# A change to a kernel

A Trainium2 kernel in raw Bass. Each change is traced through the code before it is run; then its result is given, and at the end why.

## The inputs

From the reference program:

~~~python
D_MODEL = 1024
BATCH = 1
SEQ = 256
DEPTH = 2
CTX_LEN = 256
GRID_W = 64
N_MOD = 9
NORM_EPS = 1e-6
D_FF = 2816
ATTN_HEADS = 8
ATTN_KV_HEADS = 2
ATTN_GROUP = ATTN_HEADS // ATTN_KV_HEADS
ATTN_HEAD_DIM = 128
WINDOW = 128
ATTN_BLOCK = 128
ROPE_THETA = 10000.0
GLA_HEADS = 4
GLA_KEY_DIM = 128
GLA_VALUE_DIM = 256
GLA_GATE_RANK = 16
GLA_GATE_TEMP = 16.0
GLA_CHUNK = 64
ATTN_Q_W = ATTN_HEADS * ATTN_HEAD_DIM
ATTN_KV_W = ATTN_KV_HEADS * ATTN_HEAD_DIM
GLA_K_W = GLA_HEADS * GLA_KEY_DIM
GLA_V_W = GLA_HEADS * GLA_VALUE_DIM
CTX_SIDE_COLS = (ATTN_KV_W, ATTN_KV_W, GLA_K_W, GLA_V_W, GLA_GATE_RANK, GLA_GATE_RANK)
QUERY_SIDE_COLS = (ATTN_Q_W, GLA_K_W, GLA_V_W, D_MODEL, D_MODEL)
N_CTX_SIDE = sum(CTX_SIDE_COLS)
IN_COLS = N_CTX_SIDE + sum(QUERY_SIDE_COLS)
kernel_name = 'hybrid_flow_backbone_block'
_drawn_inputs = setup_inputs
def setup_inputs(seed: int = 0) -> dict:
    key = jax.random.key(seed)
    ks = jax.random.split(key, 24)
    f32 = jnp.float32
    def nrm(k, shape, scale):
        return jax.random.normal(k, shape, f32) * scale
    return {
        'x': nrm(ks[0], (BATCH, SEQ, D_MODEL), 1.0),
        'c': nrm(ks[1], (BATCH, D_MODEL), 1.0),
        'ctx': nrm(ks[2], (BATCH, CTX_LEN, D_MODEL), 1.0),
        'c_ctx': nrm(ks[3], (D_MODEL,), 1.0),
        'w_mod': nrm(ks[4], (DEPTH, D_MODEL, N_MOD * D_MODEL), 0.5 * D_MODEL ** -0.5),
        'b_mod': nrm(ks[5], (DEPTH, N_MOD * D_MODEL), 0.02),
        'norm_w': 1.0 + nrm(ks[6], (DEPTH, 3, D_MODEL), 0.02),
        'ffn1_w13': nrm(ks[7], (DEPTH, D_MODEL, 2 * D_FF), D_MODEL ** -0.5),
        'ffn1_w2': nrm(ks[8], (DEPTH, D_FF, D_MODEL), D_FF ** -0.5),
        'ffn2_w13': nrm(ks[9], (DEPTH, D_MODEL, 2 * D_FF), D_MODEL ** -0.5),
        'ffn2_w2': nrm(ks[10], (DEPTH, D_FF, D_MODEL), D_FF ** -0.5),
        'w_in': nrm(ks[11], (DEPTH, D_MODEL, IN_COLS), D_MODEL ** -0.5),
        'q_norm_w': 1.0 + nrm(ks[12], (DEPTH, ATTN_HEAD_DIM), 0.02),
        'k_norm_w': 1.0 + nrm(ks[13], (DEPTH, ATTN_HEAD_DIM), 0.02),
        'attn_sink': nrm(ks[14], (DEPTH, ATTN_HEADS), 0.5),
        'gla_gate_w_fwd': nrm(ks[15], (DEPTH, GLA_GATE_RANK, GLA_K_W), GLA_GATE_RANK ** -0.5),
        'gla_gate_b_fwd': nrm(ks[16], (DEPTH, GLA_K_W), 0.1),
        'gla_gate_w_bwd': nrm(ks[17], (DEPTH, GLA_GATE_RANK, GLA_K_W), GLA_GATE_RANK ** -0.5),
        'gla_gate_b_bwd': nrm(ks[18], (DEPTH, GLA_K_W), 0.1),
        'gla_norm_w': 1.0 + nrm(ks[19], (DEPTH, GLA_VALUE_DIM), 0.02),
        'w_branch_attn': nrm(ks[20], (DEPTH, ATTN_Q_W, D_MODEL), ATTN_Q_W ** -0.5),
        'w_branch_gla': nrm(ks[21], (DEPTH, GLA_V_W, D_MODEL), GLA_V_W ** -0.5),
        'w_out': nrm(ks[22], (DEPTH, D_MODEL, D_MODEL), D_MODEL ** -0.5),
    }
def setup_inputs(seed=0):
    import zlib
    import numpy as np
    out = dict(_drawn_inputs(seed))
    spreads = {}
    factors = {'norm_w': 6.308,
     'q_norm_w': 8.0,
     'k_norm_w': 8.0,
     'attn_sink': 8.0,
     'gla_gate_w_fwd': 2.927,
     'gla_gate_b_fwd': 8.0,
     'gla_gate_w_bwd': 2.771,
     'gla_gate_b_bwd': 8.0,
     'gla_norm_w': 8.0}
    for name, (base, spread) in spreads.items():
        noise = np.random.default_rng([zlib.crc32(name.encode()), seed]).standard_normal(out[name].shape)
        drawn = base * np.exp(spread * noise) if base else spread * noise
        out[name] = jnp.asarray(drawn.astype(out[name].dtype))
    for name, factor in factors.items():
        out[name] = (out[name] * factor).astype(out[name].dtype)
    return out
~~~

## The kernel

This version passes the check below. Parts that the changes do not touch are left out, as marked.

~~~python
from contextlib import ExitStack
import numpy as np
import concourse.bass as bass
import concourse.mybir as mybir
F32 = mybir.dt.float32
F32R = mybir.dt.float32r
U8 = mybir.dt.uint8
ALU = mybir.AluOpType
ACT = mybir.ActivationFunctionType
AX = mybir.AxisListType
P = 128
D = 1024
LN_EXP = "natural_log_exp_and_others"
KT = D // P
S = 256
T2 = 2 * S
NTB = T2 // P
DEPTH = 2
N_MOD = 9
# ... lines 20 to 26 left out
SCALE = P ** -0.5
# ... lines 28 to 31 left out
UW = 256
UN = KT * UW
COL = dict(ak=0, av=256, gk=512, gv=1024, lr=2048, aq=2080, gq=3104, gr=3616, ga=4640, gg=5664)
LEVELS = [64, 32, 16, 8, 4, 2, 1]
MW = 2048
MOD_Q = 4
MOD_M = 32
MODS = DEPTH * N_MOD
FIRST_MODS = MW // D
MODS_IN_FFN = [(2, 6), (8, 4), (12, 5), (17, 1)]
LAST_MOD = MODS - 1
X_ONLY = N_MOD + 5
def schedule():
    start, n = {}, 0
    def take(name, count):
        nonlocal n
        start[name] = n
        n += count
# ... lines 50 to 61 left out
    return start
START = schedule()
N_UNITS = START["end"]
def mod_pieces(k):
# ... lines 66 to 72 stand in the diff
def mod_ends(k):
    return {f: FIRST_MODS + pieces[-1] // KT for f, pieces in mod_pieces(k).items() if pieces[-1] % KT == KT - 1}
def hybrid_backbone(nc, a, out):
    ctx = ExitStack()
    with ctx:
        def sb(name, shape, dt=F32, stack=ctx):
            return stack.enter_context(nc.sbuf_tensor(name, shape, dt))
        def sem(name):
            return ctx.enter_context(nc.semaphore(name))
        PS = ctx.enter_context(nc.psum_tensor("PS", [P, 8, 512], F32))
        xT = sb("xT", [P, KT, T2])
        hH = sb("hH", [P, KT, T2], F32R)
        hL = sb("hL", [P, KT, T2], F32R)
# ... lines 86 to 88 left out
        mraw = sb("mraw", [P, 2, MW])
        mod = sb("mod", [P, DEPTH * N_MOD * KT, 2])
        bmodT = sb("bmodT", [P, DEPTH * N_MOD * KT])
        nwT = sb("nwT", [P, DEPTH * 3 * KT])
# ... lines 93 to 99 stand in the diff
        ropeC = sb("ropeC", [P, S])
        ropeS = sb("ropeS", [P, S])
        amask = sb("amask", [P, 2, P])
        lmask = sb("lmask", [P, len(LEVELS), P], U8)
# ... lines 104 to 109 left out
        mrow = sb("mrow", [P, MW // MOD_Q])
# ... lines 111 to 115 left out
        with ExitStack() as r:
            xin = sb("xin", [P, NTB, D], stack=r)
# ... lines 118 to 178 left out
        mraw_in = [sem("mraw_in0"), sem("mraw_in1")]
# ... lines 180 to 183 left out
        first_half = sem("first_half")
        first_row = sem("first_row")
        first_t = sem("first_t")
# ... lines 187 to 193 stand in the diff
        cst_zero = sem("cst_zero")
        mod_row = sem("mod_row")
        mod_t = sem("mod_t")
        coefg_ready = sem("coefg_ready")
        mod_done = sem("mod_done")
# ... lines 199 to 315 left out
        def first_buf(kt):
            return (mraw, mfirst_a, mfirst_b, mfirst_b)[kt // 2][:, kt % 2 + (2 if kt // 2 == 3 else 0), :]
# ... lines 318 to 323 left out
        def mod_buf(p):
            return mraw[:, 0, p % 2 * D:(p % 2 + 1) * D]
        gate = mraw[:].rearrange("p a b -> p (a b)").rearrange("p (k t) -> p k t", k=KT)
        GATE_STEPS = [[[(3, 0, KT)], [(4, 0, 4)], [(4, 4, KT)], [(5, 0, 3)], [(5, 3, KT)], [(6, 0, KT)], [(7, 0, KT)], []],
                      [[(3, 0, KT), (4, 0, KT)]] + [[(t, 0, KT)] for t in (5, 6, 7)]]
        LR_SET = [5, 2]
# ... lines 330 to 335 stand in the diff
        FULL = [KT, 0, 6, 0, 0, 0, 0]
        WAIT_C = [None, 4, 6, 4, 4, None]
        def sum_bank(n, c):
# ... lines 339 to 341 left out
        def halves(n):
            cs = range(norm_tokens(n) // S)
            return [(kt, c) for kt in range(FULL[n]) for c in cs] + [(kt, c) for c in cs for kt in range(FULL[n], KT)]
# ... lines 345 to 357 left out
        PAIR_OF = {START[("ffn_in", k)] + f: (f % 2, GROUPS * k + f // 2 + 1) for k in range(2 * DEPTH) for f in range(FT)}
        block = ctx.enter_context(nc.Block())
        @block.sync
        def _(sp):
            sp.dma_start(rows[0:16, 2, :], a["cond_rows"]).then_inc(rows_in, 16)
            sp.dma_start(ident[:], a["c_ident"]).then_inc(ident_in, 16)
            sp.dma_start(xin[:, 0:2, :], a["x"][0].rearrange("(t p) d -> p t d", p=P)).then_inc(x_in, 16)
            sp.dma_start(xin[:, 2:4, :], a["ctx"][0].rearrange("(t p) d -> p t d", p=P)).then_inc(x_in, 16)
            def load(n, view, shape=KT):
                if n >= 2:
                    sp.wait_ge(lo_ready, 2 * n - 2)
                dst = raw[:, n % 2, :].rearrange("p (k c) -> p k c", k=shape)
                sp.dma_start(dst, view).then_inc(raw_in[n % 2], 16)
            def load_pair(n, f, view):
                if n >= 2:
                    sp.wait_ge(lo_ready, 2 * n - 2)
                dst = raw[:, n % 2, :].rearrange("p (k e c) -> p e k c", k=KT, e=2)
                sp.dma_start(dst[:, 0], view[:, :, f * P:(f + 1) * P]).then_inc(raw_in[n % 2], 16)
                sp.dma_start(dst[:, 1], view[:, :, D_FF + f * P:D_FF + (f + 1) * P]).then_inc(gate_in[f % 2], 16)
            def load_first(kt, part):
                src = a["w_mod"][0][kt * P:(kt + 1) * P, 0:MW].rearrange("p (v e c) -> p e v c", v=2, e=2)[:, part]
                sp.dma_start(first_view(kt, part), src).then_inc(mfirst_in[part][kt], 16)
            def load_mod(p):
                (l, j), kt = divmod(FIRST_MODS + p // KT, N_MOD), p % KT
                if p == KT * (MODS_IN_FFN[1][0] - FIRST_MODS):
                    sp.wait_ge(br_done, 2 * KT)
                if p == KT * (LAST_MOD - FIRST_MODS):
                    sp.wait_ge(br_done, 4 * KT)
                if p < 2:
                    sp.wait_ge(mod_mm, p + 1)
                else:
                    sp.wait_ge(mod_acc, 2 * (p - 1))
                sp.dma_start(mod_buf(p), a["w_mod"][l][kt * P:(kt + 1) * P, j * D:(j + 1) * D]).then_inc(mraw_in[p % 2], 16)
            for kt in range(KT):
                load_first(kt, 0)
            for f in range(2):
                load_pair(START[("ffn_in", 0)] + f, f, w13_d[0])
# ... lines 395 to 400 stand in the diff
            def load_gates(l):
                sp.wait_ge(gw_zero, 1)
                if l:
                    sp.wait_ge(lg_done, GH * l)
                sp.dma_start(gw[0:RANK, 0, :], a["gla_gate_w_fwd"][l]).then_inc(gw_in, 16)
                sp.dma_start(gw[RANK:2 * RANK, 1, :], a["gla_gate_w_bwd"][l]).then_inc(gw_in, 16)
            for k in range(2 * DEPTH):
                l = k // 2
                if k % 2 == 1:
                    n = START[("attn_proj", l)]
                    cols = [COL["av"], COL["ak"]] + [COL["aq"] + j * UW for j in range(4)]
                    for j, c in enumerate(cols):
                        load(n + j, win_d[l][:, :, c:c + UW])
                    n = START[("gate_a", l)]
                    for i in range(4):
                        load(n + i, win_d[l][:, :, COL["ga"] + i * UW:COL["ga"] + (i + 1) * UW])
                    load_gates(l)
                    n = START[("gla_proj", l)]
                    def load_in(n, c):
                        load(n, win_d[l][:, :, c:c + UW])
                    sp.wait_ge(lo_ready, 2 * n - 2)
                    sp.dma_start(low_rank(raw, n % 2), win_d[l][:, :, COL["lr"]:COL["lr"] + 2 * RANK]).then_inc(raw_in[n % 2], 16)
# ... lines 423 to 445 left out
                for f in range(FT + 2):
# ... lines 447 to 451 left out
                    if k == 3 and f == 3:
                        sp.wait_ge(m_ready, DEPTH * KT)
                        sp.dma_start(bias_row, a["b_mod"][DEPTH - 1][(N_MOD - 1) * D:N_MOD * D].rearrange("(q c) -> q c", q=4)
                                     .partition_broadcast(P)).then_inc(brow_in, 16)
                    if f >= 2:
                        for p in pieces.get(f if k == 3 else f - 2, ()):
# ... lines 458 to 460 left out
            for b in range(4):
                tok, own = b // 2, slice(b % 2 * 512, (b % 2 + 1) * 512)
                sp.wait_ge(out_ready, b + 1)
                sp.dma_start(out[0][tok * P:(tok + 1) * P, own], xout[:, tok, own]).then_inc(out_in_dram, 16)
            sp.wait_ge(out_in_dram, 16 * 4)
        @block.gpsimd
        def _(pool):
            nc.gpsimd.memset(epsc[:, 0:1], EPS)
# ... lines 469 to 479 stand in the diff
                for d, at in ((0, P - 1), (1, 0)):
                    b = b2[:, d, :].rearrange("p (n m) -> p n m", m=P)
                    ins = nc.gpsimd.tensor_tensor(
                        dq[:, 0, d, :].rearrange("p (n m) -> p n m", m=P),
                        b[:, :, at:at + 1].to_broadcast([P, NTB, P]), b, ALU.subtract)
                ins.then_inc(lv_diff, 1)
                for v, m in enumerate(LEVELS):
# ... lines 487 to 493 left out
                    fm = bv[:, 0, :, 0, m - 1:m].to_broadcast([P, nb, m])
                    bm = bv[:, 1, :, 1, 0:1].to_broadcast([P, nb, m])
# ... lines 496 to 499 left out
            def add_squares(n):
                pool.wait_ge(xn_done, norm_at(n, KT - 1, 0))
                for kt in range(1, ADDED):
# ... lines 503 to 505 left out
                    nc.gpsimd.tensor_tensor(sq[:, 0, S:T2], sq[:, 0, S:T2], sq[:, kt, S:T2], ALU.add).then_inc(sq_add_c, 1)
# ... lines 507 to 513 left out
        def _(act):
# ... lines 515 to 522 left out
            def prep(n, rows=False, only=None):
# ... lines 524 to 528 left out
                for e in range(2) if only is None else (only,):
                    if e and n in PAIR_OF:
                        f, count = PAIR_OF[n]
                        act.wait_ge(gate_in[f], 16 * count)
# ... lines 533 to 542 left out
            def norm(n):
# ... lines 544 to 555 left out
                def log(c):
                    own = slice(c * S, (c + 1) * S)
                    act.wait_ge(ss_done, 2 * n + c + 1)
                    nc.scalar.activation(rstd[:, own], PS[:, sum_bank(n, c), own], ACT.Ln, bias=epsc[:, 0:1], scale=1.0 / D).then_inc(ln_done, 1)
                def root(c):
                    own = slice(c * S, (c + 1) * S)
                    act.wait_ge(ln_done, 2 * n + c + 1)
                    nc.scalar.activation(rstd[:, own], rstd[:, own], ACT.Exp, scale=-0.5).then_inc(rstd_done, 1)
                def high(kt, c):
                    own = slice(c * S, (c + 1) * S)
                    shift = mod[:, (N_MOD * l + 3 * j) * KT + kt, c:c + 1]
                    if n == 0:
                        act.wait_ge(xn_done, first_at(kt, c))
                        nc.scalar.copy(hH[:, kt, own], sq[:, kt, own]).then_inc(h_hi, 1)
                        return
                    act.wait_ge(xn_done, norm_at(n, kt, c))
                    nc.scalar.activation(hH[:, kt, own], sq[:, kt, own], ACT.Identity, bias=shift).then_inc(h_hi, 1)
# ... lines 573 to 595 left out
                if n:
                    prep(second, only=0)
                    for kt in range(WAIT_C[n] + 1, KT):
                        square(n, kt, 1)
                    prep(second, only=1)
                    log(1)
# ... lines 602 to 607 stand in the diff
                n = START[("ffn_in", k)]
                for i in range(GROUPS):
# ... lines 610 to 615 stand in the diff
                    nc.scalar.activation(sg[:, 0, 0:T], PS[:, 0, 0:T], ACT.Silu).then_inc(silu_done, 1)
                    prep(u + 2, rows=i == GROUPS - 1)
# ... lines 618 to 623 stand in the diff
                    nc.scalar.copy(hidH[:, 2 * i:2 * i + 2, 0:T], sg[:, :, 0:T]).then_inc(hid_hi, 1)
                n = START[("ffn_out", k)]
                for g in range(GROUPS):
# ... lines 627 to 629 left out
            def attn_proj(l):
                n = START[("attn_proj", l)]
                act.wait_ge(half_done, 2 * (n + 1))
                for b in (0, 2):
                    nc.scalar.copy(vH[:, b:b + 2, :], PS[:, 2 * b:2 * b + 2, 0:UW]).then_inc(v_hi, 1)
# ... lines 635 to 640 left out
                def rsq(j):
                    for e, (t, T) in enumerate(qk_tiles(l, j)):
# ... lines 643 to 645 left out
                        nc.scalar.activation(qrs[:, e, 0:T], PS[:, 6 + e, 0:T], ACT.Ln, bias=epsc[:, 0:1], scale=1.0 / P).then_inc(qk_ln, 1)
                    for e, (t, T) in enumerate(qk_tiles(l, j)):
                        act.wait_ge(qk_ln, t + 1)
                        nc.scalar.activation(qrs[:, e, 0:T], qrs[:, e, 0:T], ACT.Exp, scale=-0.5).then_inc(qk_rs, 1)
# ... lines 650 to 670 left out
            def gate_copy(l, t, bank):
                T = qtokens(l)
                act.wait_ge(half_done, 2 * START[("gate_a", l)] + t + 1)
                if t == 0:
                    act.wait_ge(mod_sum, sum(MODS_IN_FFN[2 * l]) - FIRST_MODS)
                nc.scalar.copy(gate[:, t, 0:T], PS[:, bank, 0:T]).then_inc(ga_raw, 1)
            def exps(l, i):
# ... lines 678 to 681 left out
                for e in range(2):
                    act.wait_ge(at_nm, 2 * (A0 + i) + e + 1)
                    for g in (2 * e, 2 * e + 1):
                        nc.scalar.activation(prob[:, g, 0:nkb * P], PS[:, g, 0:nkb * P], ACT.Exp, bias=small[:, 8 + g:9 + g],
                                             scale=SCALE, accum_out=small[:, 16 + g:17 + g])
# ... lines 687 to 739 left out
            def decay(l, h):
# ... lines 741 to 748 left out
                nc.scalar.activation(b2[:], b2[:], ACT.Exp, scale=-1.0).then_inc(lg_exp, 1)
                act.wait_ge(lg_exp, q + 1)
                nc.scalar.activation(b2[:], b2[:], ACT.Ln, bias=epsc[:, 1:2]).then_inc(lg_ln, 1)
            def gla_head(l, h, n):
# ... lines 753 to 766 left out
                def level_exp(i):
                    act.wait_ge(lv_diff, 8 * q + i + 1)
                    nc.scalar.activation(level_buf(l, i), level_buf(l, i), ACT.Exp, scale=1.0 / TEMP).then_inc(lv_exp, 1)
# ... lines 770 to 777 left out
                nc.scalar.activation(dq[:, 0, :, :], dq[:, 0, :, :], ACT.Exp, scale=1.0 / TEMP).then_inc(lv_exp, 1)
# ... lines 779 to 781 left out
                nc.scalar.activation(A[:, 0:T], PS[:, 5, 0:T], ACT.Copy, scale=2.0).then_inc(diag_ready, 1)
# ... lines 783 to 804 left out
                nc.scalar.activation(dq[:, 0, :, 0:T], b2[:, :, 0:T], ACT.Exp, scale=1.0 / TEMP).then_inc(lv_exp, 1)
# ... lines 806 to 816 left out
                nc.scalar.activation(small[:, 36:36 + nb], small[:, 32:32 + nb], ACT.Ln, bias=epsc[:, 0:1], scale=1.0 / DV).then_inc(o_ln, 1)
                act.wait_ge(o_ln, q + 1)
                nc.scalar.activation(small[:, 40:40 + nb], small[:, 36:36 + nb], ACT.Exp, scale=-0.5).then_inc(o_rs, 1)
# ... lines 820 to 834 left out
            def gla(l):
# ... lines 836 to 838 left out
                for pr in range(2):
                    for z in range(2):
# ... lines 841 to 852 left out
                        nc.scalar.activation(gkq[:, :, z, 0:T], PS[:, 2 * z:2 * z + 2, 0:T], ACT.Copy,
                                             scale=1.0 if z == 0 else SCALE).then_inc(kq_ready, 1)
# ... lines 855 to 877 left out
        def _(dve):
# ... lines 879 to 886 left out
            nc.vector.tensor_copy(bmodT[:, 0:72], PS[:, 5, 0:72])
            nc.vector.tensor_copy(bmodT[:, 72:144], PS[:, 5, 128:200])
            dve.wait_ge(vec_t, 2)
            nc.vector.tensor_copy(nwT[:], PS[:, 6, 0:48])
            nc.vector.tensor_copy(vecT[:], PS[:, 6, 64:88]).then_inc(vec_ready, 1)
            for kt in range(KT):
# ... lines 893 to 903 stand in the diff
                        ins = nc.vector.tensor_scalar(mod_sums(c), mod_buf(p), by, None, ALU.mult)
                    else:
                        dve.wait_ge(mod_acc, 2 * (p - 1) + c + 1)
                        ins = nc.vector.scalar_tensor_tensor(mod_sums(c), mod_buf(p), by, mod_sums(c), ALU.mult, ALU.add)
                    ins.then_inc(mod_acc, 2 // len(cs))
            def first_rows(part):
                w = MW // MOD_Q // 2
                if part == 0:
                    dve.wait_ge(first_half, KT)
                    nc.vector.tensor_copy(mrow[:, 0:w], PS[:, 4, 0:w]).then_inc(first_row, 1)
                else:
                    dve.wait_ge(mod_mm, KT)
                    nc.vector.tensor_copy(mrow[:, w:2 * w], PS[:, 4, w:2 * w]).then_inc(mod_row, 1)
            def first_columns(part):
                if part == 0:
                    dve.wait_ge(first_t, 1)
                else:
                    dve.wait_ge(mod_t, 1)
                own = [t[:, 0:2 * KT].rearrange("p (q e j) -> p e j q", q=2, e=2)[:, part]
                       for t in (mod[:, :, 0], mod[:, :, 1], bmodT)]
                for c in range(2):
                    ins = nc.vector.tensor_tensor(own[c], PS[:, 5, part * UW:(part + 1) * UW].rearrange(
                        "p (q j z) -> p j q z", j=MOD_Q, z=MOD_M)[:, :, :, c], own[2], ALU.add)
                ins.then_inc(mod_done, 1)
            def first_coefs(part):
                dve.wait_ge(mod_done, part + 1)
                own = slice(part * HALF, (part + 1) * HALF)
                nw = nwT[:, own].unsqueeze(2).to_broadcast([P, HALF, 2])
                nc.vector.scalar_tensor_tensor(coefA[:, own, :], mod[:, KT + part * HALF:KT + (part + 1) * HALF, :], 1.0, nw,
                                               ALU.add, ALU.mult).then_inc(coef_ready, 1)
            def first_scaled(c, k0, k1):
                own = slice(c * S, (c + 1) * S)
# ... lines 936 to 939 left out
            def first_norm(c, part, also=None):
                own = slice(c * S, (c + 1) * S)
                dve.wait_ge(coef_ready, part + 1)
                dve.wait_ge(xr_done, FIRST_SCALED[part][c])
                def whole(kt):
                    nc.vector.tensor_scalar(sq[:, kt, own], sq[:, kt, own], coefA[:, kt, c:c + 1], mod[:, kt, c:c + 1],
                                            ALU.mult, ALU.add).then_inc(xn_done, 1)
                def low(kt):
                    dve.wait_ge(h_hi, first_at(kt, c))
                    nc.vector.tensor_tensor(hL[:, kt, own], sq[:, kt, own], hH[:, kt, own].bitcast(F32), ALU.subtract).then_inc(h_ready, 1)
                for kt in range(part * HALF, (part + 1) * HALF, 2):
                    whole(kt)
                    whole(kt + 1)
                    low(kt)
                    low(kt + 1)
# ... lines 955 to 973 stand in the diff
            first_columns(0)
            first_coefs(0)
            first_norm(0, 0, lambda: prep(0, only=1))
# ... lines 977 to 985 left out
            def modcol(l, j):
                return mod[:, (N_MOD * l + j) * KT:(N_MOD * l + j + 1) * KT, :]
            def norm_coefs(n):
                l, j = divmod(n, 3)
                dve.wait_ge(mod_done, MODS_FOR_NORM[n])
                nw = nwT[:, n * KT:(n + 1) * KT].unsqueeze(2).to_broadcast([P, KT, 2])
                nc.vector.scalar_tensor_tensor(coefA[:], modcol(l, 3 * j + 1), 1.0, nw, ALU.add, ALU.mult).then_inc(coef_ready, 1)
            def norm(n):
# ... lines 994 to 1000 left out
                def low(kt, c):
                    own = slice(c * S, (c + 1) * S)
                    dve.wait_ge(h_hi, norm_at(n, kt, c))
                    nc.vector.scalar_tensor_tensor(hL[:, kt, own], sq[:, kt, own], shift[:, kt, c:c + 1],
                                                   hH[:, kt, own].bitcast(F32), ALU.add, ALU.subtract).then_inc(h_ready, 1)
# ... lines 1006 to 1028 left out
            def gate_coefs(n):
                l, j = divmod(n, 3)
                dve.wait_ge(mod_done, MODS_FOR_GATE[n])
                nc.vector.tensor_scalar(coefG[:], modcol(l, 3 * j + 2), 1.0 if j == 1 else 0.5, None, ALU.mult).then_inc(coefg_ready, 1)
            def residual(n, kt, c):
# ... lines 1034 to 1050 left out
                own = slice(c * S, (c + 1) * S)
                nc.vector.scalar_tensor_tensor(xT[:, kt, own], PS[:, kt, own], coefG[:, kt, c:c + 1], xT[:, kt, own],
                                               ALU.mult, ALU.add).then_inc(x_ready, 1)
            def add_squares(n, kt, c=None):
# ... lines 1055 to 1057 left out
                if at:
                    dve.wait_ge(sq_add, at)
                nc.vector.tensor_tensor(sq[:, 0, a0:a1], sq[:, 0, a0:a1], sq[:, kt, a0:a1], ALU.add).then_inc(sq_add, 1)
            def ffn(k):
# ... lines 1062 to 1071 stand in the diff
                        mod_row_gate()
                for i in range(GROUPS):
                    u, g = n + 2 * i, g0 + i
                    if i:
# ... lines 1076 to 1103 left out
            def attn_proj(l):
# ... lines 1105 to 1117 left out
                def rotate(j):
# ... lines 1119 to 1122 left out
                    for e, (t, T) in enumerate(qk_tiles(l, j)):
                        dve.wait_ge(qk_parts, t + 1)
                        nc.vector.tensor_tensor(qn[:, e, 0:S], qt[:, e, 0, :], qt[:, e, 1, :], ALU.add).then_inc(qk_rot, 1)
# ... lines 1126 to 1147 left out
            def maxima(l, i):
                A0, (kv, qb) = set0[l], SETS[l][i]
                k0, nkb = keys(qb)
                for e in range(2):
                    done, two = 2 * (A0 + i) + e, slice(2 * e, 2 * e + 2)
                    dve.wait_ge(at_score, done + 1)
                    if qb < 2:
                        other = PS[:, two, (1 - qb) * P:(2 - qb) * P]
                        nc.vector.tensor_tensor(other, other, amask[:, qb:qb + 1, :].to_broadcast([P, 2, P]), ALU.add).then_inc(at_masked, 1)
                        dve.wait_ge(at_masked, 2 * masked(l, i) + e + 1)
                    nc.vector.tensor_reduce(small[:, two], PS[:, two, 0:nkb * P], AX.X, ALU.max).then_inc(at_max, 1)
# ... lines 1159 to 1166 left out
            def scale(l, i):
                A0, (kv, qb) = set0[l], SETS[l][i]
                k0, nkb = keys(qb)
                for e in range(2):
                    done, den = 2 * (A0 + i) + e, small[:, 28 + 2 * e:30 + 2 * e]
                    dve.wait_ge(at_exp, done + 1)
                    nc.vector.tensor_tensor(den, small[:, 16 + 2 * e:18 + 2 * e], small[:, 24 + 2 * e:26 + 2 * e], ALU.add).then_inc(at_den, 1)
# ... lines 1174 to 1212 left out
            def branch_g(l):
# ... lines 1214 to 1218 left out
                for t in range(KT):
# ... lines 1220 to 1225 left out
                    nc.vector.tensor_tensor(merged[:, t, 0:T], merged[:, t, 0:T], mpart[:, t % 2, 0:T], ALU.add).then_inc(br_done, 1)
# ... lines 1227 to 1231 left out
            def decay_min(l, h):
                q = GH * l + h
                dve.wait_ge(lg_done, q + 1)
                for d, at in ((0, BIAS_F), (1, BIAS_B)):
                    nc.vector.tensor_scalar(dq[:, 0, d, :], PS[:, 4 + d, :], vecT[:, at + GH * l + h:at + GH * l + h + 1], 0.0,
                                            ALU.add, ALU.min).then_inc(lg_min, 1)
# ... lines 1238 to 1248 left out
            def gla_head(l, h, n):
# ... lines 1250 to 1264 left out
                def state(which):
# ... lines 1266 to 1272 left out
                    nc.vector.scalar_tensor_tensor(st[:, which, :], st[:, which - 1, :], dec[:, d, blk:blk + 1], src,
                                                   ALU.mult, ALU.add).then_inc(st_step, 1)
# ... lines 1275 to 1389 left out
            for l in range(DEPTH):
                if l:
                    norm(3 * l)
                if l == 0:
# ... lines 1394 to 1396 left out
                    nc.vector.tensor_copy(lmask[:], lmask_f[:]).then_inc(lmask_ready, 1)
# ... lines 1398 to 1406 left out
            dve.wait_ge(mod_done, MODS)
            dve.wait_ge(xtok_done, 2)
            for b in range(4):
# ... lines 1410 to 1415 left out
                nc.vector.tensor_tensor(o, o, x_tok[tok][:, q:q + 2, :], ALU.add).then_inc(out_ready, 1)
        @block.tensor
        def _(pe):
            mm = nc.tensor.matmul
# ... lines 1420 to 1425 left out
            def unit_cols(n, bank, rh, rl, T, tiles=2, step=1, between=None):
                wh, wl = weights(n % 2)
                for m in range(tiles):
                    pe.wait_ge(lo_ready, 2 * n + (m if tiles == 2 else 1) + 1)
                    for kt in range(KT):
                        ins = mm3(PS[:, bank + m * step, 0:T], wh[:, kt, m * P:(m + 1) * P], wl[:, kt, m * P:(m + 1) * P],
                                  rh[:, kt, 0:T], rl[:, kt, 0:T], kt == 0, kt == KT - 1)
                        if between and kt % 2 == 1 and kt < KT - 1:
                            between.pop(0)()
                    ins.then_inc(half_done, 3 - tiles)
                    if between and m == 0 and tiles == 2:
                        between.pop(0)()
# ... lines 1438 to 1464 left out
            def first_two(norm, step, bank, way):
                n, cs = next_units(norm)[0], norm_tokens(norm) // S
# ... lines 1467 to 1504 left out
            def unit_rows(n, bank, between=None):
                pe.wait_ge(lo_ready, 2 * n + 2)
                wh, wl = weights(n % 2)
                for b in range(NTB):
# ... lines 1509 to 1514 left out
                    if between and b < NTB - 1:
                        between.pop(0)()
                ins.then_inc(half_done, 2)
                for step in between or ():
                    step()
            def first_piece(kt, part):
                w = MW // MOD_Q // 2
# ... lines 1522 to 1524 left out
                for j in range(MOD_Q):
                    ins = mm(PS[j * MOD_M:(j + 1) * MOD_M, 4, part * w:(part + 1) * w].rearrange("m (v c) -> m v c", v=2), cst[:, kt, :],
                             first_view(kt, part)[:, :, j * P:(j + 1) * P], start=kt == 0, stop=kt == KT - 1)
                ins.then_inc(mod_mm if part else first_half, 1)
            def first_turn(part):
                if part == 0:
                    pe.wait_ge(first_row, 1)
                else:
                    pe.wait_ge(mod_row, 1)
                    pe.wait_ge(mod_done, 1)
                for q in (2 * part, 2 * part + 1):
# ... lines 1536 to 1552 stand in the diff
                for e in range(2):
                    ins = mm(PS[:, 4 + e, :], ones[:], mod_sums(0)[:, e * 512:(e + 1) * 512], start=True, stop=True)
# ... lines 1555 to 1566 stand in the diff
            nc.tensor.transpose(PS[:, 5, 128:200], rows[0:72, 1, :], ident[0:72, 0:72]).then_inc(vec_t, 1)
            nc.tensor.transpose(PS[:, 6, 0:48], rows[0:48, 3, :], ident[0:48, 0:48])
            nc.tensor.transpose(PS[:, 6, 64:88], rows[64:88, 3, :], ident[64:88, 64:88]).then_inc(vec_t, 1)
            nc.tensor.transpose(PS[:, 7, 0:16], rows[0:16, 2, :], ident[0:16, 0:16]).then_inc(vec_t, 1)
# ... lines 1571 to 1573 left out
            for kt in range(KT):
                for t in range(NTB):
                    ins = nc.tensor.transpose(PS[:, kt, t * P:(t + 1) * P], xin[:, t, kt * P:(kt + 1) * P], ident[:])
                ins.then_inc(x_t, 1)
            def sums(n, c, tiles=None):
                own = slice(c * S, (c + 1) * S)
                if n:
                    pe.wait_ge(x_ready, half_at(n, sum_bank(n, c), norm_tokens(n) // S - 1))
                for kt in tiles or (0, KT - 2, KT - 1):
# ... lines 1583 to 1588 left out
                    ins = mm(PS[:, sum_bank(n, c), own], ones[:], sq[:, kt, own], start=kt == 0, stop=kt == KT - 1)
# ... lines 1590 to 1600 left out
            def ffn(k):
                T, g0 = tokens(k), GROUPS * k
                n, ends = START[("ffn_in", k)], mod_ends(k)
                if k == 0:
                    first_units()
                else:
# ... lines 1607 to 1619 stand in the diff
                    wh = WH[:, (n + g) % 2, :].rearrange("p (k c) -> p k c", k=2)
                    wl = WL[:, (n + g) % 2, :].rearrange("p (k c) -> p k c", k=2)
                    return mm3(PS[:, m, a0:a1], wh[:, e, m * P:(m + 1) * P], wl[:, e, m * P:(m + 1) * P],
                               hidH[:, f, a0:a1], hidL[:, f, a0:a1], f == 0, f == FT - 1, a0 > 0)
                def down_rows(g, e, b):
                    f, tok, own = 2 * g + e, slice(b // 2 * P, (b // 2 + 1) * P), slice(b % 2 * 512, (b % 2 + 1) * 512)
                    wh = WH[:, (n + g) % 2, :].rearrange("p (k c) -> p k c", k=2)[:, e, own]
                    wl = WL[:, (n + g) % 2, :].rearrange("p (k c) -> p k c", k=2)[:, e, own]
                    mm(PS[:, 4 + b, :], hidH[:, f, tok], wh, start=f == 0, stop=False)
                    mm(PS[:, 4 + b, :], hidH[:, f, tok], wl, start=False, stop=False)
                    return mm(PS[:, 4 + b, :], hidL[:, f, tok], wh, start=False, stop=f == FT - 1)
                if k == 3:
                    pe.wait_ge(mod_done, MODS)
# ... lines 1633 to 1652 left out
                pe.wait_ge(mod_done, sum(MODS_IN_FFN[k]))
# ... lines 1654 to 1709 left out
            def attn_proj(l):
# ... lines 1711 to 1714 left out
                def qk_sums(j):
                    for e, (t, T) in enumerate(qk_tiles(l, j)):
# ... lines 1717 to 1719 left out
                        mm(PS[:, 6 + e, 0:T], ones[:], qsq[:, e, 0:T], start=True, stop=True).then_inc(qk_ss, 1)
                def swaps(j):
                    for e, (t, T) in enumerate(qk_tiles(l, j)):
                        pe.wait_ge(qk_n, t + 1)
                        mm(PS[:, 2 * (j % 3) + e, 0:S], swap[:], qn[:, e, 0:S], start=True, stop=True).then_inc(qk_swap, 1)
# ... lines 1725 to 1983 left out
def shape_constants():
    p = np.arange(P)
    tok = np.arange(S)
    half, quarter = P // 2, P // 4
    grid_w = 64
    inv_freq = (np.float32(10000.0) ** (-np.arange(0, half, 2, dtype=np.float32) / np.float32(half))).astype(np.float32)
    pos = np.where((p < half)[:, None], (tok // grid_w)[None, :], (tok % grid_w)[None, :]).astype(np.float32)
    angle = (pos * inv_freq[p % quarter][:, None]).astype(np.float32)
    sign = np.where(p % half < quarter, -1.0, 1.0).astype(np.float32)[:, None]
    swap = np.zeros((P, P), np.float32)
    swap[p, np.where(p % half < quarter, p + quarter, p - quarter)] = 1.0
    q, k = p[:, None], p[None, :]
    amask = np.stack([np.where(k <= q, 0.0, -1e30), np.where(k >= q, 0.0, -1e30)], 1).astype(np.float32)
# ... lines 1997 to 2003 stand in the diff
    nc = bacc.Bacc("TRN2", target_bir_lowering=False, num_devices=1, dynamic_dma_scratch_size=1024)
    arrays = {n: np.ascontiguousarray(inputs[n]) for n in _INPUTS}
    arrays["cond_rows"] = np.concatenate([np.asarray(inputs["c"]).reshape(KT, P), np.asarray(inputs["c_ctx"]).reshape(KT, P)])
    arrays.update(shape_constants())
    aps = {n: nc.dram_tensor(f"in_{n}", v.shape, mybir.dt.from_np(v.dtype), kind="ExternalInput").ap() for n, v in arrays.items()}
    out = nc.dram_tensor("out_x", (1, S, D), F32, kind="ExternalOutput").ap()
# ... lines 2010 to 2012 left out
~~~

## The check

Each version is built for the chip and then run in the instruction-level simulator with its race detector on. The run must end, and the outputs must be finite and agree with the reference within bounds. A version can fail by a data race, a semaphore race, a deadlock, NaN or inf, wrong values, a read of memory that it has not written, or a refusal by the build. The simulator fills memory that was never written with NaN and refuses most reads of bytes that still belong to an earlier tile. The race detector takes semaphore waits and drains, with what follows from them, as order. Queue order serves between TensorE's matmuls and transposes, except in the row-tile case below; on another engine it does not order a compute instruction's write after an earlier compute instruction's read, whatever the distance. It also counts as data races, when nothing orders them, two engines on one PSUM bank and 32-partition quadrant, reads included; two matmuls from different row tiles of one tiling mode into one bank and quadrant; and two Pool instructions in which different Q7 cores both read or both write the same 16 partitions, the cores being counted from each operand's start partition. A wait on an engine's compute instruction covers its earlier compute instructions. Most reads of SBUF or PSUM bytes last written under another tensor's name are refused, padding included.

## Change 1, to the kernel above

~~~diff
--- before.py
+++ after.py
@@ -66,7 +66,7 @@
     first, count = MODS_IN_FFN[k]
     pieces, f, p = {}, 3 if count == 1 else 0, KT * (first - FIRST_MODS)
     for i in range(count):
-        for some in ((1,) * KT if count == 1 else (2, 2, 2, 1, 1) if count == 4 else (2, 2, 2, 2) if i < 3 or count == 5 else (3, 3, 2)):
+        for some in ((1,) * KT if count == 1 else (2, 2, 2, 1, 1) if count == 4 else (3, 2, 2, 1) if i < 3 or count == 5 else (4, 3, 1)):
             pieces[f] = range(p, p + some)
             f, p = f + 1, p + some
     return pieces
@@ -93,7 +93,7 @@
         vecT = sb("vecT", [P, 24])
         Q_NORM, K_NORM, BIAS_F, BIAS_B, GLA_NORM = 0, 2, 4, 12, 20
         cst = sb("cst", [P, KT, MOD_M])
-        pick = sb("pick", [P, 2, MOD_M])
+        fold = sb("fold", [P, 32])
         ident = sb("ident", [P, P])
         ones = sb("ones", [P, P])
         swap = sb("swap", [P, P])
@@ -187,7 +187,8 @@
         xr_done = sem("xr_done")
         mod_acc = sem("mod_acc")
         mod_sum = sem("mod_sum")
-        pick_ready = sem("pick_ready")
+        fold_in = sem("fold_in")
+        mod_turned = sem("mod_turned")
         x_t = sem("x_t")
         x_ready = sem("x_ready")
         eps_ready = sem("eps_ready")
@@ -330,6 +331,8 @@
         LR_BANK = 2
         def low_rank(t, par):
             return t[:, par, :].rearrange("p (k c) -> p k c", k=KT)[:, :, 0:2 * RANK]
+        def conditions(v):
+            return range(1 if v >= X_ONLY else 2)
         def mod_sums(c):
             return mraw[:, 1, c * D:(c + 1) * D]
         ADDED = 6
@@ -395,6 +398,7 @@
             for kt in range(KT):
                 load_first(kt, 1)
             sp.dma_start(lmask_f[:], a["c_lmask"]).then_inc(lmask_in, 16)
+            sp.dma_start(fold[:], a["c_fold"]).then_inc(fold_in, 16)
             sp.dma_start(negsink[:], a["attn_sink"].rearrange("l h -> (l h)").partition_broadcast(P)).then_inc(sink_in, 16)
             for dst, name in ((swap, "c_swap"), (ropeC, "c_cos"), (ropeS, "c_sin"), (amask, "c_amask")):
                 sp.dma_start(dst[:], a[name]).then_inc(const_in, 16)
@@ -469,11 +473,6 @@
             nc.gpsimd.memset(epsc[:, 1:2], 1.0).then_inc(eps_ready, 1)
             nc.gpsimd.memset(gw[:], 0.0).then_inc(gw_zero, 1)
             nc.gpsimd.memset(cst[:], 0.0).then_inc(cst_zero, 1)
-            nc.gpsimd.memset(pick[:, 0, 0:1], 1.0)
-            nc.gpsimd.memset(pick[:, 0, 1:MOD_M], 0.0)
-            nc.gpsimd.memset(pick[:, 1, 0:1], 0.0)
-            nc.gpsimd.memset(pick[:, 1, 1:2], 1.0)
-            nc.gpsimd.memset(pick[:, 1, 2:MOD_M], 0.0).then_inc(pick_ready, 1)
             def diffs(l, q):
                 T = qtokens(l)
                 pool.wait_ge(b_ready, q + 1)
@@ -602,6 +601,16 @@
                     root(1)
                 for kt in range(KT):
                     high(kt, 1)
+            def mod_first(k, f):
+                for p in mod_pieces(k).get(f, ()):
+                    v = FIRST_MODS + p // KT
+                    if p % KT == 0 and v < LAST_MOD:
+                        act.wait_ge(mraw_in[p % 2], 16 * (p // 2 + 1))
+                        if p:
+                            act.wait_ge(mod_turned, p // KT)
+                        cs = conditions(v)
+                        for c in cs:
+                            nc.scalar.activation(mod_sums(c), mod_buf(p), ACT.Copy, scale=cst[:, 0, c:c + 1]).then_inc(mod_acc, 2 // len(cs))
             def ffn(k):
                 T, g0 = tokens(k), GROUPS * k
                 nc.scalar.preload_act_table(ACT.Silu)
@@ -610,6 +619,7 @@
                     u, g = n + 2 * i, g0 + i
                     if i:
                         prep(u + 1)
+                    mod_first(k, 2 * i)
                     act.wait_ge(half_done, 2 * (u + 1))
                     if g:
                         act.wait_ge(hid_lo, g)
@@ -618,6 +628,7 @@
                     if k == 3 and i in (1, 2):
                         act.wait_ge(out_t, i)
                         nc.scalar.copy(x_tok[i - 1], PS[:, 2 + 2 * i:4 + 2 * i, :].rearrange("p a (b c) -> p (a b) c", b=2)).then_inc(xtok_done, 1)
+                    mod_first(k, 2 * i + 1)
                     act.wait_ge(half_done, 2 * (u + 2))
                     nc.scalar.activation(sg[:, 1, 0:T], PS[:, 1, 0:T], ACT.Silu).then_inc(silu_done, 1)
                     act.wait_ge(gated_b, g + 1)
@@ -893,11 +904,13 @@
                 dve.wait_ge(x_t, kt + 1)
                 nc.vector.tensor_copy(xT[:, kt, :], PS[:, kt, :]).then_inc(x_ready, 2)
             def mod_part(p):
+                if p % KT == 0 and FIRST_MODS + p // KT < LAST_MOD:
+                    return
                 first = p % KT == 0
                 dve.wait_ge(mraw_in[p % 2], 16 * (p // 2 + 1))
-                if first and p:
-                    dve.wait_ge(mod_sum, p // KT)
-                cs = range(1 if FIRST_MODS + p // KT >= X_ONLY else 2)
+                if first:
+                    dve.wait_ge(mod_turned, p // KT)
+                cs = conditions(FIRST_MODS + p // KT)
                 for c in cs:
                     by = cst[:, p % KT, c:c + 1]
                     if first:
@@ -955,19 +968,28 @@
                     if also and kt == part * HALF:
                         also()
             FIRST_SCALED = [[KT, KT + HALF], [2 * KT, 2 * KT]]
-            def mod_rows(v):
-                dve.wait_ge(mod_sum, v - 1)
-                nc.vector.tensor_copy(mrow[:, 0:D // MOD_Q], PS[:, 4, 0:D // MOD_Q]).then_inc(mod_row, 1)
+            def mod_fold(v):
+                n = 32 * len(conditions(v))
+                dve.wait_ge(mod_acc, 2 * KT * (v - 1))
+                if v > FIRST_MODS:
+                    dve.wait_ge(mod_sum, v - FIRST_MODS)
+                nc.vector.tensor_reduce(mrow[:, 0:n], mraw[:, 1, 0:32 * n].rearrange("p (b i) -> p b i", i=32), AX.X, ALU.add,
+                                        apply_transpose=True).then_inc(mod_turned, 1)
             def mod_row_gate():
                 dve.wait_ge(mod_sum, LAST_MOD - 1)
                 dve.wait_ge(brow_in, 16)
                 nc.vector.tensor_tensor(gate_row, PS[:, 4:6, :].rearrange("p a (b c) -> p (a b) c", b=2), bias_row, ALU.add).then_inc(mod_done, 1)
             def mod_columns(v):
-                dve.wait_ge(mod_t, v)
-                nc.vector.tensor_tensor(mod[:, KT * v:KT * (v + 1), :].rearrange("p (j q) c -> p j q c", j=MOD_Q),
-                                        PS[:, 5, 0:UW].rearrange("p (q j z) -> p j q z", j=MOD_Q, z=MOD_M)[:, :, :, 0:2],
-                                        bmodT[:, KT * v:KT * (v + 1)].rearrange("p (j q) -> p j q", j=MOD_Q).unsqueeze(3)
-                                        .to_broadcast([P, MOD_Q, KT // MOD_Q, 2]), ALU.add).then_inc(mod_done, 1)
+                dve.wait_ge(mod_sum, v - 1)
+                own = slice(KT * v, KT * (v + 1))
+                for g in range(P // 32):
+                    lanes = slice(32 * g, 32 * g + 32)
+                    if v >= X_ONLY:
+                        total = PS[lanes, 5, 0:32].rearrange("p (k g) -> p k g", g=4)[:, :, g].unsqueeze(2).to_broadcast([32, KT, 2])
+                    else:
+                        total = PS[lanes, 5, 0:64].rearrange("p (c k g) -> p k c g", c=2, g=4)[:, :, :, g]
+                    ins = nc.vector.tensor_tensor(mod[lanes, own, :], total, bmodT[lanes, own].unsqueeze(2).to_broadcast([32, KT, 2]), ALU.add)
+                ins.then_inc(mod_done, 1)
             first_scaled(0, 0, KT)
             first_rows(0)
             prep(0, only=0)
@@ -1062,10 +1084,10 @@
                 T, g0 = tokens(k), GROUPS * k
                 n, pieces, ends = START[("ffn_in", k)], mod_pieces(k), mod_ends(k)
                 def mods(f):
-                    if f - 1 in ends and k < 3:
-                        mod_rows(ends[f - 1])
                     for p in pieces.get(f, ()):
                         mod_part(p)
+                    if f in ends and k < 3:
+                        mod_fold(ends[f])
                     if f - 1 in ends and k < 3:
                         mod_columns(ends[f - 1])
                     elif f - 1 in ends:
@@ -1536,17 +1558,11 @@
                     ins = nc.tensor.transpose(PS[:, 5, q * P:(q + 1) * P], mrow[:, q * P:(q + 1) * P], ident[:])
                 ins.then_inc(mod_t if part else first_t, 1)
             def mod_total(v):
-                w = D // MOD_Q
-                pe.wait_ge(mod_acc, 2 * KT * (v - 1))
-                pe.wait_ge(mod_row, v - 1)
+                n = 32 * len(conditions(v))
                 if v == FIRST_MODS:
-                    pe.wait_ge(pick_ready, 1)
-                cs = range(1 if v >= X_ONLY else 2)
-                for c in cs:
-                    for j in range(MOD_Q):
-                        ins = mm(PS[j * MOD_M:(j + 1) * MOD_M, 4, 0:w], pick[:, c, :], mod_sums(c)[:, j * w:(j + 1) * w],
-                                 start=c == 0, stop=c == cs[-1])
-                ins.then_inc(mod_sum, 1)
+                    pe.wait_ge(fold_in, 16)
+                pe.wait_ge(mod_turned, v - FIRST_MODS + 1)
+                mm(PS[:, 5, 0:n], fold[:].unsqueeze(1).to_broadcast([P, 4, 32]), mrow[:, 0:n], start=True, stop=True).then_inc(mod_sum, 1)
             def mod_total_gate():
                 pe.wait_ge(mod_acc, 2 * KT * (LAST_MOD - 1))
                 pe.wait_ge(xtok_done, 2)
@@ -1555,12 +1571,6 @@
                 ins.then_inc(mod_sum, 1)
             def nothing():
                 pass
-            def mod_turn(v):
-                pe.wait_ge(mod_row, v)
-                pe.wait_ge(mod_done, v)
-                for q in range(D // MOD_Q // P):
-                    ins = nc.tensor.transpose(PS[:, 5, q * P:(q + 1) * P], mrow[:, q * P:(q + 1) * P], ident[:])
-                ins.then_inc(mod_t, 1)
             pe.wait_ge(ident_in, 16)
             pe.wait_ge(rows_in, 16 * 9)
             nc.tensor.transpose(PS[:, 5, 0:72], rows[0:72, 0, :], ident[0:72, 0:72])
@@ -1607,13 +1617,12 @@
                     first_two(ffn_norm(k), lambda u, kt, c, end: cols_step(u, kt, c, end, 2, -2), 3, -2)
                 for f in range(2, FT):
                     pe.wait_ge((gated_a, gated_b)[f % 2], g0 + f // 2)
-                    add_mods, turn_mods = nothing, nothing
+                    steps = [nothing] * 7
                     if f - 1 in ends and k < 3:
-                        add_mods, turn_mods = lambda: mod_total(ends[f - 1]), lambda: mod_turn(ends[f - 1])
+                        steps[5] = lambda: mod_total(ends[f - 1])
                     elif f - 1 in ends:
-                        add_mods = mod_total_gate
-                    unit_cols(n + f, 2 + f % 2, hH, hL, T, step=-2,
-                              between=[nothing, add_mods, nothing, turn_mods] + [nothing] * 3)
+                        steps[1] = mod_total_gate
+                    unit_cols(n + f, 2 + f % 2, hH, hL, T, step=-2, between=steps)
                 n = START[("ffn_out", k)]
                 def down(g, e, m, a0=0, a1=T):
                     f = 2 * g + e
@@ -1997,7 +2006,7 @@
     lmask = np.stack([((q // (2 * m) == k // (2 * m)) & (q // m != k // m)) for m in LEVELS], 1).astype(np.float32)
     return {"c_ident": np.eye(P, dtype=np.float32), "c_ones": np.ones((P, P), np.float32), "c_swap": swap,
             "c_cos": np.cos(angle).astype(np.float32), "c_sin": (np.sin(angle) * sign).astype(np.float32),
-            "c_amask": amask, "c_lmask": lmask}
+            "c_amask": amask, "c_lmask": lmask, "c_fold": (p[:, None] % 32 == np.arange(32)[None, :]).astype(np.float32)}
 def kernel(**inputs):
     import concourse.bacc as bacc
     from concourse.bass_utils import run_bass_kernel_spmd
~~~

### Trace

1. The diff, in its order.
- `mod_pieces`: splits (2,2,2,2) become (3,2,2,1), and (3,3,2) becomes (4,3,1).
- SBUF: `pick` is replaced by `fold` [P,32]. Semaphores: `pick_ready` goes, `fold_in` and `mod_turned` come.
- Helper `conditions(v)`: two conditions below `X_ONLY` = 14, else one.
- SP: loads `fold`. Pool: five `pick` memsets go.
- ACT: new `mod_first` writes `mod_sums(c)` (mraw[:,1]) for the first piece of each mod below 17 and increments `mod_acc`. It is called before each of the two `half_done` waits.
- DVE: `mod_part` skips those pieces. `mod_rows` becomes `mod_fold`, a transposing reduce into `mrow`. `mod_columns` reads bank 5 by quadrant.
- PE: `mod_total` becomes one matmul into bank 5. `mod_turn` goes, and the slot is `steps[5]`.
- Constants: `c_fold` is added.

2. Piece counts. In k=0 there are six mods: three take 4 slots (3+2+2+1=8) and three take 3 slots (4+3+1=8), so 12+9=21 slots, f=0..20. FFN width 2816/128 gives FT=22, so `f-1 in ends` is reached at f=21. In k=2 five mods take 20 slots. k=1 keeps (2,2,2,1,1), also 20 slots. Every piece is covered.

3. Arithmetic of the fold. For two conditions n=64, and `mraw[:, 1, 0:2048]` is viewed as 64 blocks of 32. With each 32x32 block transposed before the reduce, mrow[32q+i, b] holds the sum over quadrant q of column 32b+i. The matmul with fold[p, j] = (p%32 == j), repeated four times, gives row m the total of column 32b + m%32. Model column 128k+32g+i is block 4k+g, plus 32 for c=1. `"p (c k g) -> p k c g"` selects exactly that. One condition gives n=32 and `"p (k g)"`. The values agree, provided `apply_transpose` has that block meaning; the Trainium skill gives DVE transpose 32x32 blocks but does not describe this option of the reduce.

4. Who writes `fold` before the matmul? SP's DMA with `fold_in`, and PE does `pe.wait_ge(fold_in, 16)` at v=2. That closes it. `cst` is also read by ACT, whose earlier order is taken up in step 5.

5. mraw[:,1] at the first ACT write: `load_mod(0)` waits only `mod_mm` 1, while `first_buf` uses mraw[:,1] for kt=1. Can ACT write before PE read it? ACT's norm 0 does `high(kt, 1)` for all kt before it ends, and each waits `xn_done`. The second half of that comes after DVE's `coef_ready` 2, `mod_done` 2, `mod_t`, PE's `mod_row` and DVE's `mod_mm` KT. Since norm 0 comes before FFN 0, all eight pieces are done, the `cst` readers included. It closes.

6. `mrow` and bank 5. `mod_fold(2)` follows DVE's `mod_t` wait, so the old transposes have read `mrow`. For v=3 it waits `mod_sum` 1, which is PE's matmul of v=2. The matmul of v=3 waits `mod_turned` 2, whose reduce on DVE follows `mod_columns(2)`, so the bank-5 reads are covered. The gate matmuls wait `mod_acc` 256, after `mod_columns(16)`. PE and DVE never meet in bank 5.

7. `mod_turned`: DVE increments it once for v=2..16, 15 in all. ACT at p=8 waits 1, at p=112 waits 14, and DVE at p=120 waits 15. Each count is available. ACT's p=8 comes in slot f=4 and the fold in slot f=3, so no cycle shows in the printed order. Some of the DVE lines around `mods` are left out.

8. `mod_acc` now has two incrementing engines. For p=0, cs is 0 and 1, so ACT issues two activations, each `.then_inc(mod_acc, 2 // len(cs))`, which is +1: A0 (c=0) and A1 (c=1). DVE skips p=0 and reaches p=1 with `dve.wait_ge(mraw_in[1], 16)`. For c=0 it then does `dve.wait_ge(mod_acc, 2 * (p - 1) + c + 1)`, which is `mod_acc >= 1`. A0 alone meets it.

9. Can DVE's piece increment before A1's? DVE's c=0 instruction D0 starts after A0 and ends with +1 on `mod_acc`. Nothing makes D0 wait for A1. The piece-1 load waits `mod_mm` 2, and `mraw_in[1]` says nothing of ACT. ACT's queue orders A0 and A1 with each other only, and the Trainium skill makes the engines independent streams synchronized by semaphores. So the value 2 is either A0+A1 or A0+D0.

10. The next DVE wait, c=1, is `mod_acc >= 2`. Before the change the value 2 meant that c=1 of piece 0 was done, because DVE made every increment in order. Now A0+D0 can meet it while A1 still writes `mod_sums(1)`, which D1 then reads and rewrites. SP has the same trouble: for p=2 it waits `mod_acc >= 2*(2-1)` = 2 and then loads over `mod_buf(0)`, which A1 may still be reading. Both waits can be met by different increments.

11. Does timing hide it? ACT's 1024 columns at 1.2 GHz take about 0.85 us plus overhead, and DVE's two-input fp32 pass over 1024 columns about 1.2 us. A1 was queued right behind A0, so it probably ends first and the values may come out right. Between engines the detector takes only semaphore waits and drains, with what follows from them, as order, so a typical schedule does not excuse the ambiguous wait.

12. Later trips: at p=8 ACT adds to 17 and 18. DVE at p=9 waits 17 for c=0 and 18 for c=1, with the same hole. For p=96 and above (v>=14) there is one condition and one +2, so the wait for 2(p-1)+1 needs the whole ACT step and no hole exists. Across mods ACT is held by `mod_turned`, after `mod_fold` has waited `2 * KT * (v - 1)`, so those increments are ordered.

13. Legality elsewhere. The per-quadrant adds take one PSUM input starting in the output's own quadrant, and `bmodT` is in SBUF with the same lanes. The ACT `Copy` scale is a [P,1] fp32 pointer. The matmul outputs at most 64 columns in one bank. `fold` is 128 bytes per partition against 256 for `pick`, so space shrinks.

14. Weighing. The first fault met is in FFN 0: the `mod_acc >= 2` waits on DVE (p=1, c=1) and SP (p=2), which ACT's second increment or DVE's first can meet. It holds structurally on every schedule. The data race on `mod_sums(1)` and `mod_buf(0)` is its consequence. A refusal of the transposing reduce is a lesser risk. The expected outcome is a semaphore race.

Verdict before the run: it fails with a semaphore race (chance of passing: 10 in 100).

### Result

The version was refused by the build.

~~~text
AssertionError: matmul: the stationary operand (lhsT) lowers to [[32, 128], [0, 4], [1, 32]], which must be a [K, M] pattern with exactly one free dimension (got 3 dims including the partition dim); slice or rearrange lhsT so its free dims merge (the compiler back end: "RHS AP can only have one free dimension")
  line 1625, in ffn: unit_cols(n + f, 2 + f % 2, hH, hL, T, step=-2, between=steps)
  line 1456, in unit_cols: between.pop(0)()
  line 1622, in <lambda>: steps[5] = lambda: mod_total(ends[f - 1])
  line 1565, in mod_total: mm(PS[:, 5, 0:n], fold[:].unsqueeze(1).to_broadcast([P, 4, 32]), mrow[:, 0:n], start=True, stop=True).then_inc(mod_sum, 1)
~~~

## Trying a fix

The build refuses the stationary operand in `mod_total`. `fold` is [P, 32], and `fold[:].unsqueeze(1).to_broadcast([P, 4, 32])` lowers to [[32, 128], [0, 4], [1, 32]]: partitions, a repeat of step 0 and 32 columns. Steps 0 and 1 cannot merge, so two free dimensions remain where one is allowed. The change's new matmul line brings this in. The repair can give all 128 output partitions the folded totals from a plain [128, 32] operand: four matmuls, one per 32-partition quadrant of bank 5, as the old `pick` matmuls did in bank 4. A 128-column `fold` would need 384 more bytes per partition. Steps 8 to 10 found a separate fault that the refusal hid; DVE's first wait after ACT's piece must cover both ACT increments.

~~~diff
--- before.py
+++ after.py
@@ -917,5 +917,5 @@
                         ins = nc.vector.tensor_scalar(mod_sums(c), mod_buf(p), by, None, ALU.mult)
                     else:
-                        dve.wait_ge(mod_acc, 2 * (p - 1) + c + 1)
+                        dve.wait_ge(mod_acc, 2 * p if p % KT == 1 else 2 * (p - 1) + c + 1)
                         ins = nc.vector.scalar_tensor_tensor(mod_sums(c), mod_buf(p), by, mod_sums(c), ALU.mult, ALU.add)
                     ins.then_inc(mod_acc, 2 // len(cs))
@@ -1563,5 +1563,7 @@
                     pe.wait_ge(fold_in, 16)
                 pe.wait_ge(mod_turned, v - FIRST_MODS + 1)
-                mm(PS[:, 5, 0:n], fold[:].unsqueeze(1).to_broadcast([P, 4, 32]), mrow[:, 0:n], start=True, stop=True).then_inc(mod_sum, 1)
+                for g in range(P // 32):
+                    ins = mm(PS[32 * g:32 * g + 32, 5, 0:n], fold[:], mrow[:, 0:n], start=True, stop=True)
+                ins.then_inc(mod_sum, 1)
             def mod_total_gate():
                 pe.wait_ge(mod_acc, 2 * KT * (LAST_MOD - 1))
~~~

Each matmul has a one-free-dimension operand and its own quadrant, and the last one signals. For p=1 DVE now needs 2, for p=9 18, before any increment of its own, so DVE's and SP's waits count both ACT increments. No space is added. The remaining risks are the transposing reduce, whose block meaning is assumed, and the left-out DVE order around `mods`, where the later `steps[5]` might deadlock. Chance of passing: 77 in 100.

The patched version passed the check.

The run confirms that the patched kernel builds and passes the check. It was not run on a chip. The four quadrant matmuls cure the refusal and keep the fold, at the price of three more matmuls per mod; a 128-column `fold` would also meet the builder's rule. The `mod_acc` hunk makes DVE's first instruction on the piece after ACT's wait for ACT's second activation, the one for the second condition of the same piece. No run tested it alone, so its need is not proven. The forecast's deadlock risk rested on left-out lines.

## Why change 1 failed

The rule is the builder's, and its message states it: the stationary operand takes partitions and one free dimension. This four-fold repeat of 32 columns fits it only if it is stored in memory or issued as separate matmuls. Before the change, `pick[:, c, :]` met the rule: it was a plain slice of 32 columns, and the loop over `j` placed its result in each quadrant.

On a chip. The build refuses this version, so no program exists and nothing reaches a chip.

The trace in hindsight. Step 13 went wrong. It was headed as a legality check, yet of the matmul it said only "The matmul outputs at most 64 columns in one bank". Step 3 used the four-fold repeat for arithmetic alone and assumed that a broadcast view may be stationary.

Steps 8 to 10 hold on the code: at p=1 the value 2 of `mod_acc` could be two ACT increments or one ACT and one DVE increment. The DVE increment is ordered neither after the wait of SP nor after ACT's second increment, which both waits counted. No run shows this in the failing version, since the build stopped first. In the patched version DVE's first increment comes after both of ACT's, which also makes SP's wait for 2 unambiguous. Step 14 called the `mod_acc` waits in FFN 0 the first fault met and expected a semaphore race; the build refused the matmul before any such check. It ranked a build refusal low, and for the wrong instruction.

To carry over. When a change passes a broadcast or rearranged view as a matmul's stationary operand, write out its steps and counts and check that the free dimensions merge into one; do this before weighing any synchronization fault, since a refusal by the build comes first.
